# A change to a kernel

A Trainium2 kernel in Tile. Each change is traced through the code before it is run; then its result is given, and at the end why.

## The inputs

From the reference program:

~~~python
D_MODEL = 1024
BATCH = 1
SEQ = 256
DEPTH = 2
N_GROUPS = 4
GROUP_WIDTH = D_MODEL // N_GROUPS
D_MIX = N_GROUPS * GROUP_WIDTH
HEAD_DIM = 64
CHUNK = 64
EPS = 1e-6
MASK_VALUE = -1e30
MIN_POS = 1e-30
HA = GROUP_WIDTH // HEAD_DIM
DK_A = HEAD_DIM
DV_A = HEAD_DIM
HB = GROUP_WIDTH // HEAD_DIM
DK_B = HEAD_DIM // 2
DV_B = HEAD_DIM
GLA_GATE_RANK = 16
GLA_GATE_NORMALIZER = 16.0
HC = GROUP_WIDTH // HEAD_DIM
MLA_Q_RANK = 256
MLA_KV_RANK = 128
MLA_NOPE = 64
MLA_ROPE = 32
MLA_V = HEAD_DIM
ROPE_THETA = 10000.0
Q_BLOCK = 128
HD = GROUP_WIDTH // HEAD_DIM
DK_D = HEAD_DIM
DV_D = HEAD_DIM
GDN_CONV = 4
D_FF = 2816
FFN_CONV = 3
IN_SPLITS = (
    HA * DK_A, HA * DK_A, HA * DV_A, HA * DV_A,
    HB * DK_B, HB * DK_B, HB * DV_B, GLA_GATE_RANK, HB * DV_B,
    MLA_Q_RANK, MLA_KV_RANK, MLA_ROPE,
    HD * DK_D, HD * DK_D, HD * DV_D, HD, HD, HD * DV_D,
)
D_IN = sum(IN_SPLITS)
N_HEADS_A = 4
N_HEADS_B = 4
N_HEADS_C = 4
N_HEADS_D = 4
N_KV_D = 2
IDX_HEADS = 8
def setup_inputs(seed=0):
    out = dict(first_inputs(seed))
    for name, value in second_inputs(seed + 1).items():
        if name != "x":
            out[name + "_2"] = value
    return out
def setup_inputs(seed=0):
    import zlib
    import numpy as np
    out = dict(_drawn_inputs(seed))
    spreads = {}
    factors = {'lambda_k1_2': 4.733,
     'lambda_q2_2': 3.273,
     'lambda_k2_2': 3.541,
     'diff_subln_2': 46.564,
     'sinks_2': 32.013,
     'norm_post_mix_2': 4.28,
     'norm_pre_mlp_2': 4.3,
     'norm_post_mlp_2': 14.652,
     'b_forget_2': 26.36}
    for name, (base, spread) in spreads.items():
        noise = np.random.default_rng([zlib.crc32(name.encode()), seed]).standard_normal(out[name].shape)
        drawn = base * np.exp(spread * noise) if base else spread * noise
        out[name] = jnp.asarray(drawn.astype(out[name].dtype))
    for name, factor in factors.items():
        out[name] = (out[name] * factor).astype(out[name].dtype)
    return out
~~~

## The kernel

This version passes the check below. Parts that the changes do not touch are left out, as marked.

~~~python
import math
from contextlib import ExitStack
import numpy as np
import concourse.bass as bass
import concourse.tile as tile
from concourse import mybir
from concourse._compat import with_exitstack
F = mybir.dt.float32
FR = mybir.dt.float32r
BF = mybir.dt.bfloat16
I32 = mybir.dt.int32
U8 = mybir.dt.uint8
AF = mybir.ActivationFunctionType
OP = mybir.AluOpType
AX = mybir.AxisListType
PSUM = bass.MemoryType.PSUM
D = 1024
S = 256
FF1 = 2816
FF2 = 4096
EPS = 1e-6
NEG = -1e30
ORDER1 = (6, 7, 4, 5, 0, 1, 2, 3)
ORDER2 = (0, 1, 4, 5, 2, 3, 6, 7)
LEVELS = (32, 16, 8, 4, 2, 1)
WMAX = 1088
LOOK = 2
RAW = 3
SPLIT = {"mix": ("asv", ""), "ffn": ("asv", "")}
NPOOL = 2
TAIL = 3
MIXW = (3256, 3404)
def host_constants():
    P = np.arange(128)
    i, j = P[:, None], P[None, :]
    c = {}
    c["ident"] = np.eye(128)
    c["upper"] = np.concatenate([(i <= j), np.ones((128, 128))], 1)
    c["after"] = (i > j)
    m1 = -1.0 * np.concatenate([(i // 2 == j // 2) & (i > j), (i // 2 == j // 2) & (i < j)], 1)
    ms = []
    for s in (2, 4, 8, 16, 32, 64):
        ms.append((i // (2 * s) == j // (2 * s)) & (i // s % 2 == 1) & (j // s % 2 == 0))
    c["causal"] = np.where(j <= i, 0.0, NEG)
    scan = np.ones((128, 256))
    scan[:, ::64] = 0.0
    c["scan"] = scan
    inv1 = (10000.0 ** (-np.arange(0, 32, 2, dtype=np.float64) / 32)).astype(np.float32)
    ang = (np.arange(S, dtype=np.float32)[:, None] * inv1[None]).astype(np.float32).astype(np.float64)
    ang = ang.reshape(2, 128, 16).transpose(1, 0, 2)
    c["cos1"] = np.concatenate([np.cos(ang), np.cos(ang)], 2).reshape(128, 64)
    c["sin1"] = np.concatenate([-np.sin(ang), np.sin(ang)], 2).reshape(128, 64)
    off, n = {}, 0
    for k, v in c.items():
        off[k] = (n, v.shape[1])
        n += v.shape[1]
    f32 = np.concatenate([np.asarray(v, np.float32) for v in c.values()], 1)
    lm = []
    for s in LEVELS:
        jj = np.arange(64)
        lm.append(P[:, None] // s == 2 * (jj // s)[None])
    cm = np.concatenate([np.eye(128), np.where(j <= i, 0.0, NEG), np.where(j > i, 0.0, NEG), m1] + ms, 1)
    cm = np.concatenate(lm + [cm], 1)
    inv = np.concatenate([10000.0 ** (-np.arange(32) / 32.0), 10000.0 ** (-np.arange(16) / 16.0)])
    return np.ascontiguousarray(f32), np.ascontiguousarray(cm, np.float32), np.ascontiguousarray(inv[None], np.float32), off
CF, CM, CI, COFF = host_constants()
SLOTS = {"d": (("d0", 256, 4), ("d1", 1024, 9), ("d2", 2048, 14)),
         "c": (("c0", 256, 3), ("c1", 1024, 12), ("c2", 2048, 12)),
         "a": (("a0", 256, 2), ("a1", 1024, 7), ("a2", 2048, 10)),
         "b": (("c0", 256, 3), ("c1", 1024, 12), ("c2", 2048, 12)),
         "G": (("g2", 2048, 6),)}
SLOTS["m"] = SLOTS["d"]
SLOTS["e"] = (("c0", 256, 3), ("c1", 1024, 12), ("g2", 2048, 6))
GROUP2 = {"dsa": ("d", "d"), "diff": ("c", "c"), "forg": ("a", "a"), "slid": ("e", "e2")}
SLOTS["e2"] = SLOTS["e"]
PLAN2 = ("dsa", "diff", "forg", "slid")
RUN2 = (0, 1, 0, 2, 3, 0, 1, 2, 3)
STAG = {"d": "d", "m": "d", "c": "c", "b": "c", "a": "a", "e": "e", "e2": "e"}
BANKS = {"m": ("pd", "pa"), "d": ("pd", "pd"), "c": ("pc", "pc"), "a": ("pa", "pa"), "b": ("pa", "pa"), "e": ("pa", "pa"), "e2": ("acc", "acc")}
ACCS = ("acc", "acc", "pa", "pa")
NBANK = {"acc": 2, "pd": 2, "pc": 2, "pa": 2}
def _view(shape):
    names = " ".join("abcd"[:len(shape) - 1])
    return f"p ({names}) -> p {names}"
class K:
    def __init__(self, ctx, tc, a):
        self.tc, self.nc, self.a = tc, tc.nc, a
        e = ctx.enter_context
        self.cst = e(tc.tile_pool(name="cst", bufs=1))
        self.wp = e(tc.tile_pool(name="wp", bufs=1))
        self.xp = e(tc.tile_pool(name="xp", bufs=1))
        self.zp = e(tc.tile_pool(name="zp", bufs=1))
        self.sm = e(tc.tile_pool(name="sm", bufs=4))
        self.ps = e(tc.tile_pool(name="ps", bufs=1, space=PSUM))
        self.units, self.made, self.nexti, self.emitted = [], {}, 0, 0
        self.g, self.turn, self.na, self.npool = "m", False, 0, ()
        nc = self.nc
        cf = self.cst.tile([128, CF.shape[1]], F, name="cf")
        nc.sync.dma_start(cf, a["cf"])
        self.cf = cf
        self.cu = self.cst.tile([128, 64 * len(LEVELS)], U8, name="cu")
        self.cb = self.cst.tile([128, CM.shape[1] - 64 * len(LEVELS)], BF, name="cb")
        self.ident = self.c("ident")
        self.identb = self.cb[:, 0:128]
        self.hpi = self.cst.tile([128, 1], F, name="hpi")
        nc.vector.memset(self.hpi, math.pi / 2)
        self.mhalf = self.cst.tile([128, 8], F, name="mhalf")
        nc.vector.memset(self.mhalf, -0.5)
    def masks(self):
        nc = self.nc
        n = 64 * len(LEVELS)
        for dst, o, w in ((self.cb, n, 704), (self.cb, n + 704, 704), (self.cu, 0, n)):
            t = self.wp.tile([128, WMAX], F, name="raw", bufs=RAW)[:, :w]
            nc.sync.dma_start(t, self.a["cm"][:, o:o + w])
            o = o - n if dst is self.cb else o
            nc.vector.tensor_copy(dst[:, o:o + w], t)
    def c(self, name):
        o, n = COFF[name]
        return self.cf[:, o:o + n]
    def acc(self):
        self.na += 1
        return self.bank(ACCS[self.na % len(ACCS)])
    def bank(self, tag):
        return self.ps.tile([128, 512], F, name=tag, tag=tag, bufs=NBANK[tag])
    def pt(self):
        self.turn = not self.turn
        return self.bank(BANKS[self.g][self.turn])
    def acc4(self):
        return [[self.bank("acc"), self.bank("acc")], [self.bank("pc"), self.bank("pc")]]
    def z(self, shape, name, g=None, dt=F, bufs=None):
        e = 2 if dt == BF else 4
        n = math.prod(shape[1:])
        for tag, size, cnt in SLOTS[g or self.g]:
            if n * e <= size:
                t = self.zp.tile([128, size // e], dt, name=name, tag=tag, bufs=cnt)
                return t[:shape[0], :n].rearrange(_view(shape), **dict(zip("abcd", shape[1:])))
        raise AssertionError(name)
    def s(self, n, name, bufs=None, dt=F):
        return self.sm.tile([128, 8], dt, name=name, tag="s" + STAG[self.g], bufs=24)[:, :n]
    def bc_load(self, ap, n, name, g=None):
        t = self.z([128, n], name, g)
        self.nc.sync.dma_start(t, bass.AP(tensor=ap.tensor, offset=ap.offset, ap=[[0, 128], [1, n]]))
        return t
    def col_load(self, ap, rows, name):
        nc = self.nc
        r = self.z([128, 128], "colraw")
        nc.sync.dma_start(r[:rows], bass.AP(tensor=ap.tensor, offset=ap.offset, ap=[[128, rows], [1, 128]]))
        p = self.pt()
        nc.tensor.transpose(p[:, :rows], r[:rows], self.ident[:rows, :rows])
        t = self.z([128, rows], name)
        nc.scalar.activation(t, p[:, :rows], AF.Copy)
        return t
    def rsq(self, ssq, n, mul, add, name="rs"):
        g = self.nc.gpsimd
        m = self.s(n, "rq_m")
        if isinstance(mul, (list, tuple)):
            w = n // len(mul)
            for i, (mu, ad) in enumerate(zip(mul, add)):
                g.tensor_scalar(m[:, i * w:(i + 1) * w], ssq[:, i * w:(i + 1) * w], mu, ad, op0=OP.mult, op1=OP.add)
        else:
            g.tensor_scalar(m, ssq, mul, add, op0=OP.mult, op1=OP.add)
        return self.pow(m, n, name)
    def pow(self, m, n, name="rs"):
        y = self.s(n, name)
        self.nc.gpsimd.tensor_tensor(y, m, self.mhalf[:, :n], OP.pow)
        return y
    def plan(self, key, ap, rows, nk, c0, n):
        for u in range(rows // (128 * nk)):
            self.units.append((key + (u,), ap, u * 128 * nk, nk, c0, n))
    def emit(self, i):
        key, ap, r0, nk, c0, n = self.units[i]
        nc = self.nc
        ld = ap.shape[-1]
        raw = self.wp.tile([128, WMAX], F, name="raw", bufs=RAW)
        h = self.wp.tile([128, WMAX], FR, name="wh", bufs=LOOK + 1)
        l = self.wp.tile([128, WMAX], FR, name="wl", bufs=LOOK + 1)
        src = bass.AP(tensor=ap.tensor, offset=ap.offset + r0 * ld + c0, ap=[[ld, 128], [128 * ld, nk], [1, n]])
        tot = nk * n
        raw, h, l = raw[:, :tot], h[:, :tot], l[:, :tot]
        nc.sync.dma_start(raw.rearrange("p (k n) -> p k n", n=n), src)
        c, s = SPLIT["mix" if ap.shape[-1] in MIXW else "ffn"]
        if "asv"[i % 3] in c:
            nc.scalar.activation(h, raw, AF.Copy)
        else:
            nc.vector.tensor_copy(h, raw)
        e = nc.gpsimd if "asv"[i % 3] in s or i in self.npool else nc.vector
        e.tensor_tensor(l, raw, h.bitcast(F), OP.subtract)
        self.made[i] = (h.rearrange("p (k n) -> p k n", n=n), l.rearrange("p (k n) -> p k n", n=n))
    def unit(self, key):
        i = self.nexti
        assert self.units[i][0] == key, (self.units[i][0], key)
        for j in range(i, min(i + LOOK + 1, len(self.units))):
            if j >= self.emitted:
                self.emit(j)
                self.emitted = j + 1
        self.nexti += 1
        return self.made.pop(i)
    def mm3(self, out, a, b, first, last):
        (ah, al), (bh, bl) = a, b
        t = self.nc.tensor
        t.matmul(out, ah, bh, start=first, stop=False, skip_group_check=True)
        t.matmul(out, ah, bl, start=False, stop=False, skip_group_check=True)
        t.matmul(out, al, bh, start=False, stop=last, skip_group_check=True)
    def tm(self, xT, *blocks):
        xh, xl = xT
        outs = [self.acc(), self.acc()]
        c = 0
        for key, nk, n in blocks:
            for u in range(8 // nk):
                h, l = self.unit(key + (u,))
                for t in range(2):
                    ts = slice(t * 128, t * 128 + 128)
# ... lines 213 to 217 left out
        return outs
    def fm(self, xT, key, out=None):
        xh, xl = xT
        out = (self.acc() if out is None else out).rearrange("p (f t) -> p f t", f=2)
        for u in range(2):
            h, l = self.unit(key + (u,))
            for f in range(2):
                c = slice(f * 128, f * 128 + 128)
                for k in range(4):
                    kk = 4 * u + k
                    self.mm3(out[:, f], (h[:, k, c], l[:, k, c]), (xh[:, kk], xl[:, kk]), kk == 0 and f == 0, kk == 7)
        return out
    def fm_early(self, xT, key):
        nc = self.nc
        xh, xl = xT
        ps = [self.bank("pd")[:, :256], self.bank("pa")[:, :256]]
        for u in range(2):
            h, l = self.unit(key + (u,))
            for t in range(2):
                ts = slice(t * 128, t * 128 + 128)
# ... lines 238 to 247 left out
    def tsplit(self, src, t, hT, lT, k0, nk):
        nc = self.nc
        for g in range(0, nk, 4):
            n = min(4, nk - g)
            p = self.pt().rearrange("p (k i) -> p k i", k=4)
            for k in range(n):
                nc.tensor.transpose(p[:, k], src[:, (g + k) * 128:(g + k + 1) * 128], self.ident)
            o = (slice(None), slice(k0 + g, k0 + g + n), slice(t * 128, t * 128 + 128))
            nc.scalar.activation(hT[o], p[:, :n], AF.Copy)
            nc.vector.tensor_tensor(lT[o], p[:, :n], hT.bitcast(F)[o], OP.subtract)
    def new_xT(self, name="xT", n=8, bufs=1):
        return (self.xp.tile([128, n, 256], FR, name=name + "h", bufs=bufs),
                self.xp.tile([128, n, 256], FR, name=name + "l", bufs=bufs))
# ... lines 261 to 274 left out
    def halves(self, t):
        return [self.x[t][:, 512 * i:512 * i + 512] for i in range(2)]
    def pre_norm(self, gain, t, xT):
        nc = self.nc
        xs = self.halves(t)
        r = self.sum_sq(*xs)
        for hf in range(2):
            xn = self.z([128, 512], "nxn")
            nc.vector.scalar_tensor_tensor(xn, xs[hf], r, gain[hf], op0=OP.mult, op1=OP.mult)
            self.tsplit(xn, t, xT[0], xT[1], 4 * hf, 4)
    def post_norm(self, accs, gain, t):
        nc = self.nc
        r = self.sum_sq(*accs[t], True)
        ys = []
        for hf in range(2):
            y = self.z([128, 512], "ny")
            nc.vector.tensor_tensor(y, accs[t][hf], gain[hf], OP.mult)
            ys.append(y)
        for y, x in zip(ys, self.halves(t)):
            nc.vector.scalar_tensor_tensor(x, y, r, x, op0=OP.mult, op1=OP.add)
    def norms(self, accs, post, pre):
        xT = None if pre is None else self.new_xT()
        for t in range(2):
            self.g = "da"[t]
            if accs is not None:
                self.post_norm(accs, post, t)
            if pre is not None:
                self.pre_norm(pre, t, xT)
        self.g = "m"
        return xT
    def big_out(self, xT, key, order=range(8)):
        accs = self.acc4()
        steps = [(xT[0][:, kk], xT[1][:, kk], key + (kk, 0)) for kk in order]
        self.down(accs, steps, True, True)
        return accs
    def down(self, accs, steps, first, last):
        n = len(steps)
        tail = min(n, TAIL) if last else 0
# ... lines 313 to 318 left out
        units = [self.unit(s[2]) for s in steps[n - tail:]]
# ... lines 320 to 322 left out
    def down_step(self, accs, t, x, unit, first, last):
        xh, xl = x[:2]
        h, l = unit
        ts = slice(t * 128, t * 128 + 128)
        for hf in range(2):
            q = slice(hf * 512, hf * 512 + 512)
            self.mm3(accs[t][hf], (xh[:, ts], xl[:, ts]), (h[:, 0, q], l[:, 0, q]), first, last)
    @staticmethod
    def weave(*gens):
        gens = list(gens)
        while gens:
            for g in list(gens):
                try:
                    next(g)
                except StopIteration:
                    gens.remove(g)
    @staticmethod
    def phases(gens, order):
        for n, i in enumerate(order):
            if i in order[n + 1:]:
                next(gens[i])
            else:
                for _ in gens[i]:
                    pass
    def mix_out(self, m, t, y):
        self.tsplit(y, t, self.mT[0], self.mT[1], 2 * m, 2)
    def head_norm(self, src, gate, m, t, mul=1.0 / 64, add=EPS):
        nc = self.nc
        sq = self.z([128, 4, 64], "hn_sq")
        nc.scalar.activation(sq, src, AF.Square)
        ssq = self.s(4, "hn_ssq")
        nc.vector.tensor_reduce(ssq, sq, AX.X, OP.add)
        r = self.rsq(ssq, 4, mul, add)
        y = self.z([128, 4, 64], "hn_y")
        nc.vector.tensor_tensor(y, src, r[:, :, None].to_broadcast([128, 4, 64]), OP.mult)
        o = self.z([128, 256], "hn_o")
        nc.vector.tensor_tensor(o, y.rearrange("p a b -> p (a b)"), gate, OP.mult)
        self.mix_out(m, t, o)
    def softmax_av(self, t, scores, v, scale, sinkrow=None, raw=False):
        nc = self.nc
        nk = 128 * (t + 1)
        sums = self.s(4, "sm_sum")
        P = []
# ... lines 366 to 395 left out
    def av(self, t, P, v):
        nc = self.nc
        PT = []
# ... lines 399 to 414 left out
    def causal_mm(self, bv, t, start=True):
        cm = self.cb[:, 128:256]
        self.nc.tensor.matmul(bv[:, :, t * 128:t * 128 + 128], self.identb,
                              cm[:, None, :].to_broadcast([128, 2, 128]), start=start, stop=False,
                              skip_group_check=True)
    def one_head(self, q, dk):
        nc = self.nc
        out = []
        for j in range(2):
            y = self.z([128, 2, 256], "gl_q")
            nc.gpsimd.memset(y, 0.0)
            for c in range(2):
                h = 2 * j + c
                r = slice(h * dk % 128, h * dk % 128 + dk)
                nc.gpsimd.tensor_copy(y[r, c], q[r, h * dk // 128])
            out.append(y)
        return out
    def gla(self, nft, b, qm, k, v, finish, g):
# ... lines 433 to 435 left out
        A = [self.z([128, 4, 128], "gl_a") for _ in range(2)]
# ... lines 437 to 445 left out
        for lv, s in enumerate((128, 64) + LEVELS):
            E = self.z([128, nft, 256], "gl_e", g)
# ... lines 448 to 466 left out
            R = self.z([128, 2, 2, 128], "gl_r", g)
# ... lines 468 to 476 left out
            if s == 128:
# ... lines 478 to 480 left out
                X = self.z([128, 4, 128], "gl_x")
                nc.scalar.activation(X, p.rearrange("p j h i -> p (j h) i"), AF.Copy)
                continue
            M = 64 if s == 64 else 128
# ... lines 485 to 500 left out
        for t in range(2):
# ... lines 502 to 507 left out
            yield
    def mixer_a(self, l, xT):
        nc, a = self.nc, self.a
        self.g = "a"
        pq = self.fm(xT, ("aq", l))
        pf = self.fm(xT, ("af", l))
        sh = [128, 2, 256]
        sg = self.z(sh, "a_t")
        nc.scalar.activation(sg, pq, AF.Tanh, scale=0.5)
        q = self.z(sh, "a_q")
        nc.vector.scalar_tensor_tensor(q, sg, 1.0, pq, op0=OP.add, op1=OP.mult)
        e = self.z(sh, "a_t")
        nc.scalar.activation(e, pf, AF.Abs)
        nc.scalar.activation(e, e, AF.Exp, scale=-1.0)
        nc.scalar.activation(e, e, AF.Ln, bias=1.0)
        f = self.z(sh, "a_t")
        nc.vector.scalar_tensor_tensor(f, pf, 0.0, e, op0=OP.min, op1=OP.subtract)
        k = self.z(sh, "a_k")
        nc.vector.tensor_tensor(k, f, pf, OP.subtract)
        nc.scalar.activation(k, k, AF.Exp)
        if l:
            nc.scalar.activation(f, f, AF.Exp)
            for ft in range(2):
                lb, om = self.lb[:, ft:ft + 1], self.omlb[:, ft:ft + 1]
                nc.vector.tensor_scalar(f[:, ft], f[:, ft], om, lb, op0=OP.mult, op1=OP.add)
                nc.vector.tensor_scalar(k[:, ft], k[:, ft], om, None, op0=OP.mult)
            lo, hi = 2.0 ** -60, 2.0 ** 60
            nc.vector.tensor_scalar(f, f, 1e-30, None, op0=OP.max)
            f2 = self.z(sh, "a_t")
            nc.vector.tensor_scalar(f2, f, hi, 1.0, op0=OP.mult, op1=OP.min)
            nc.vector.tensor_scalar(f, f, lo, None, op0=OP.max)
            nc.scalar.activation(f, f, AF.Ln)
            nc.scalar.activation(f2, f2, AF.Ln)
            nc.vector.tensor_tensor(f, f, f2, OP.add)
        else:
            nc.vector.tensor_scalar(f, f, math.log(1e-30), None, op0=OP.max)
        b = self.z(sh, "a_b")
        for ft in range(2):
            nc.vector.tensor_tensor_scan(b[:, ft], self.c("scan"), f[:, ft], 0.0, OP.mult, OP.add)
        ps = self.tm(xT, (("ag", l), 2, 512))
        v = []
        g = []
        ng = self.half_gain(a["hgrn_norm_g"][l])
        for t in range(2):
            vt = self.z([128, 256], "a_v")
            nc.scalar.activation(vt, ps[t][:, :256], AF.Copy)
            v.append(vt)
            gs = self.z([128, 256], "a_g")
            nc.scalar.activation(gs, ps[t][:, 256:512], AF.Tanh, scale=0.5)
            gv = gs.rearrange("p (h d) -> p h d", h=4)
            nc.vector.scalar_tensor_tensor(gv, gv, 1.0, ng[:, None, :].to_broadcast([128, 4, 64]), op0=OP.add, op1=OP.mult)
            g.append(gs)
        qm = self.one_head(q, 64)
        yield
        self.g = "a"
        self.weave(self.gla(2, b, qm, k, lambda t: v[t], lambda t, o: self.head_norm(o, g[t], 0, t, add=256 * EPS), "G"))
    def mixer_b(self, l, xT):
        nc, a = self.nc, self.a
        self.g = "b"
        p = self.fm(xT, ("bqk", l))
        q = self.z([128, 1, 256], "b_q")
        k = self.z([128, 1, 256], "b_k")
        nc.scalar.activation(q[:, 0], p[:, 0], AF.Copy, scale=32 ** -0.5)
        nc.scalar.activation(k[:, 0], p[:, 1], AF.Copy)
        pv = [self.acc(), self.acc()]
        pc = self.pt()
        xh, xl = xT
        for u in range(2):
            h, lo = self.unit(("bc", l, u))
            for j in range(4):
                self.mm3(pc[:16, :256], (h[:, j, 256:272], lo[:, j, 256:272]), (xh[:, 4 * u + j], xl[:, 4 * u + j]),
                         u + j == 0, u + j == 4)
            for t in range(2):
                ts = slice(t * 128, t * 128 + 128)
                for j in range(4):
                    kk = 4 * u + j
                    self.mm3(pv[t][:, :256], (xh[:, kk, ts], xl[:, kk, ts]), (h[:, j, :256], lo[:, j, :256]), kk == 0, kk == 7)
        for u in range(2):
            h, lo = self.unit(("bg", l, u))
            for t in range(2):
                ts = slice(t * 128, t * 128 + 128)
                for j in range(4):
                    kk = 4 * u + j
                    self.mm3(pv[t][:, 256:512], (xh[:, kk, ts], xl[:, kk, ts]), (h[:, j], lo[:, j]), kk == 0, kk == 7)
        code = self.z([16, 256], "b_code")
        nc.scalar.activation(code, pc[:16, :256], AF.Copy)
        wg = self.z([16, 128], "b_wg")
        nc.sync.dma_start(wg, a["gla_w_gk2"][l])
        bg = self.col_load(a["gla_b_gk"][l], 1, "b_bg")
        pg = self.pt()[:, :256]
        nc.tensor.matmul(pg, wg, code, start=True, stop=True)
        x = self.z([128, 256], "b_x")
        nc.vector.tensor_scalar(x, pg, bg, None, op0=OP.add)
        e = self.z([128, 256], "b_e")
        nc.scalar.activation(e, x, AF.Abs)
        nc.scalar.activation(e, e, AF.Exp, scale=-1.0)
        nc.scalar.activation(e, e, AF.Ln, bias=1.0)
        nc.vector.tensor_scalar(x, x, 0.0, 1.0 / 16, op0=OP.min, op1=OP.mult)
        nc.vector.scalar_tensor_tensor(x, e, -1.0 / 16, x, op0=OP.mult, op1=OP.add)
        b = self.z([128, 1, 256], "b_b")
        nc.vector.tensor_tensor_scan(b[:, 0], self.c("scan"), x, 0.0, OP.mult, OP.add)
        v, g = [], []
        ng = self.half_gain(a["gla_norm_g"][l])
        for t in range(2):
            vt = self.z([128, 256], "a_v")
            nc.scalar.activation(vt, pv[t][:, :256], AF.Copy)
            v.append(vt)
            g.append(self.silu_gate(pv[t][:, 256:512], ng))
        qm = self.one_head(q, 32)
        yield
        self.g = "d"
        self.weave(self.gla(1, b, qm, k, lambda t: v[t], lambda t, o: self.head_norm(o, g[t], 1, t), "d"))
    def half_gain(self, ap):
        r = self.bc_load(ap, 64, "ngain")
        t = self.z([128, 64], "ngain")
        self.nc.gpsimd.tensor_scalar(t, r, 0.5, None, op0=OP.mult)
        return t
    def silu_gate(self, src, ng):
        nc = self.nc
        gs = self.z([128, 256], "a_g")
        nc.scalar.activation(gs, src, AF.Tanh, scale=0.5)
        nc.vector.scalar_tensor_tensor(gs, gs, 1.0, src, op0=OP.add, op1=OP.mult)
        gv = gs.rearrange("p (h d) -> p h d", h=4)
        nc.gpsimd.tensor_tensor(gv, gv, ng[:, None, :].to_broadcast([128, 4, 64]), OP.mult)
        return gs
    def mixer_c(self, l, xT):
        nc, a = self.nc, self.a
        self.g = "c"
# ... lines 636 to 649 left out
        def prep(t):
# ... lines 651 to 698 left out
            yield
        self.weave(prep(0), prep(1))
        yield
        self.g = "c"
# ... lines 703 to 707 left out
        def attend(t):
            def scores(bv, heads):
                self.causal_mm(bv, t)
                for i, h in enumerate(heads):
                    nc.tensor.matmul(bv[:, i], qT[t][:, h], kT[h // 2][:, h % 2, :128 * (t + 1)], start=False,
                                     stop=i == 1, skip_group_check=True)
            o, rs = yield from self.softmax_av(t, scores, lambda h, kt: V[kt][:, h], 96 ** -0.5)
            self.attn_out(o, rs, 2, t)
        self.weave(attend(0), attend(1))
    def attn_out(self, o, rs, m, t):
        y = self.z([128, 256], "hn_o")
        self.nc.vector.tensor_tensor(y.rearrange("p (h d) -> p h d", h=4), o,
                                     rs[:, :, None].to_broadcast([128, 4, 64]), OP.mult)
        self.mix_out(m, t, y)
    def rope(self, out, x, cos, sin, H, half):
        nc = self.nc
        w = 2 * half
        t1 = self.z([128, H * w], "rp1").rearrange("p (h d) -> p h d", h=H)
        t2 = self.z([128, H * w], "rp2").rearrange("p (h d) -> p h d", h=H)
        bcst = lambda c, a0, a1: c[:, None, a0:a1].to_broadcast([128, H, a1 - a0])
        nc.vector.tensor_tensor(t1, x, bcst(cos, 0, w), OP.mult)
        nc.vector.tensor_tensor(t2[:, :, :half], x[:, :, half:], bcst(sin, 0, half), OP.mult)
        nc.vector.tensor_tensor(t2[:, :, half:], x[:, :, :half], bcst(sin, half, w), OP.mult)
        nc.gpsimd.tensor_tensor(out, t1, t2, OP.add)
    def mixer_d(self, l, xT):
# ... lines 733 to 736 left out
        for g, key in enumerate(("dq", "dk", "dv")):
# ... lines 738 to 754 left out
        U, SL = self.c("upper")[:, :128], self.c("after")
        bc4 = lambda x, n: x[:, :, None].to_broadcast([128, 4, n])
        st = [{}, {}]
        def prep(t):
# ... lines 759 to 786 left out
            L = self.z([128, 4, 128], "d_L")
# ... lines 788 to 837 left out
            MT = self.z([128, 4, 128], "d_MT")
            AT = self.z([128, 4, 128], "d_AT")
            o["AT"], o["MT"] = AT, MT
            for par in range(2):
# ... lines 842 to 847 left out
                nc.gpsimd.affine_select(out=MT[:, par::2], in_=MT[:, par::2], pattern=[[0, 2], [1, 128]],
                                        compare_op=OP.is_gt, fill=0.0, base=0, channel_multiplier=-1)
        self.weave(prep(0), prep(1))
        yield
        self.g = "d"
        T, V = [None] * 2, [None] * 2
        m1, ms = self.cb[:, 384:640], self.cb[:, 640:]
        mb = lambda m: m[:, None, :].to_broadcast([128, 4, 128])
        four = lambda: self.pt().rearrange("p (h i) -> p h i", h=4)
        for t in range(2):
            MT = st[t]["MT"]
# ... lines 859 to 867 left out
        for lv in range(6):
            X = [None] * 2
# ... lines 870 to 889 left out
        TV = V
        V = lambda t, h: TV[t][:, h]
# ... lines 892 to 898 left out
        for h in range(4):
            nc.tensor.matmul(po[:, h], st[0]["AT"][:, h], v0[:, h], start=True, stop=True)
        self.head_norm(po, st[0]["gate"], 3, 0)
        kd2 = self.z([128, 4, 2, 64], "d_kd2")
        for i in range(2):
# ... lines 904 to 923 left out
        nc.scalar.activation(v1, pu, AF.Copy)
        po = self.pt()[:, :256].rearrange("p (h d) -> p h d", h=4)
        for h in range(4):
            nc.tensor.matmul(po[:, h], st[1]["qeT"][:, 2 + h // 2], Sp[:, h], start=True, stop=False)
            nc.tensor.matmul(po[:, h], st[1]["AT"][:, h], v1[:, h], start=False, stop=True)
        self.head_norm(po, st[1]["gate"], 3, 1)
    def plan_first(self, l):
        a = self.a
        w = a["w_in"][l]
        for key, nk, c, n in (("dq", 4, 2224, 256), ("dk", 4, 2480, 256), ("dv", 4, 2736, 256), ("dz", 4, 2992, 264),
                              ("aq", 4, 0, 256), ("af", 4, 256, 256), ("ag", 2, 512, 512),
                              ("bqk", 4, 1024, 256), ("bc", 4, 1280, 272), ("bg", 4, 1552, 256),
                              ("c", 2, 1808, 416)):
            self.plan((key, l), w, D, nk, c, n)
        for kk in ORDER1:
            self.plan(("out", l, kk), a["w_out"][l, kk * 128:kk * 128 + 128], 128, 1, 0, D)
        np_ = FF1 // 256
        for p in range(np_ + 1):
            if p < np_:
                self.plan(("gate", l, p), a["ffn_w_gate"][l], D, 4, p * 256, 256)
                self.plan(("up", l, p), a["ffn_w_up"][l], D, 4, p * 256, 256)
            if p:
                self.plan(("down", l, p - 1), a["ffn_w_down"][l, (p - 1) * 256:p * 256], 256, 1, 0, D)
    def first_ffn(self, l, xT):
        nc, a = self.nc, self.a
        cw = self.col_load(a["ffn_conv_w"][l], 66, "f_cw")
        np_ = FF1 // 256
        accs = self.acc4()
        g = {}
        for p in range(np_ + 1):
            if p < np_:
                pg = self.fm(xT, ("gate", l, p), self.pt()) if p else self.fm_early(xT, ("gate", l, p))
                c = self.z([128, 2, 256], "f_c")
                for f in range(2):
                    w = lambda j: cw[:, j * 22 + 2 * p + f:j * 22 + 2 * p + f + 1]
                    nc.scalar.activation(c[:, f], pg[:, f], AF.Copy, scale=w(2))
                    for d in (1, 2):
                        nc.vector.scalar_tensor_tensor(c[:, f, d:], pg[:, f, :256 - d], w(2 - d), c[:, f, d:],
                                                       op0=OP.mult, op1=OP.add)
                nc.scalar.activation(c, c, AF.Gelu_apprx_tanh)
                pu = self.fm(xT, ("up", l, p), self.pt()) if p else self.fm_early(xT, ("up", l, p))
                y = self.z([128, 2, 256], "f_y")
                nc.vector.tensor_tensor(y, c, pu, OP.mult)
                gh = self.z([128, 2, 256], "f_h", dt=FR)
                nc.scalar.activation(gh, y, AF.Copy)
                gl = self.z([128, 2, 256], "f_l", dt=FR)
                nc.vector.tensor_tensor(gl, y, gh.bitcast(F), OP.subtract)
                g[p] = (gh, gl)
            if p and p != np_ - 1:
                self.down(accs, [(g[q][0][:, k], g[q][1][:, k], ("down", l, q, k)) for q in sorted(g) if q < p for k in range(2)],
                          p == 1, p == np_)
                g = {q: v for q, v in g.items() if q >= p}
        return accs
    def gains(self, ap):
        return [self.bc_load(ap[512 * i:512 * i + 512], 512, "gain") for i in range(2)]
    def first_layer(self, l, last):
        nc, a = self.nc, self.a
        xT = self.norms(last[0], last[1], self.gains(a["pre_mix_g"][l]))
        self.mT = self.new_xT("mT")
        self.phases((self.mixer_d(l, xT), self.mixer_a(l, xT), self.mixer_b(l, xT), self.mixer_c(l, xT)), (0, 1, 2, 3, 0, 3, 1, 2))
        self.g = "m"
        g2 = self.gains(a["post_mix_g"][l])
        accs = self.big_out(self.mT, ("out", l), ORDER1)
        xT = self.norms(accs, g2, self.gains(a["pre_ffn_g"][l]))
        g4 = self.gains(a["post_ffn_g"][l])
        return self.first_ffn(l, xT), g4
    def lower_bounds(self):
        nc = self.nc
        r = self.col_load(self.a["hgrn_lb_logits"], 4, "lbr")
# ... lines 993 to 1005 left out
        self.lb = self.cst.tile([128, 2], F, name="lb")
# ... lines 1007 to 1009 left out
        self.omlb = self.cst.tile([128, 2], F, name="omlb")
        nc.vector.tensor_scalar(self.omlb, self.lb, -1.0, 1.0, op0=OP.mult, op1=OP.add)
    def rope_tables(self):
        nc = self.nc
        pi_ = self.z([128, 2], "rt_pi", dt=I32)
        p = self.a["positions_2"]
        nc.sync.dma_start(pi_, bass.AP(tensor=p.tensor, offset=p.offset, ap=[[1, 128], [128, 2]]))
# ... lines 1017 to 1026 left out
        nc.vector.tensor_scalar(k, k2, -12582912.0, None, op0=OP.add)
        c1, c2 = 6.25, 17.0 / 512
        for c in (c1, c2, 2 * math.pi - c1 - c2):
            nc.vector.scalar_tensor_tensor(ang, k, -c, ang, op0=OP.mult, op1=OP.add)
        nc.vector.tensor_scalar(ang, ang, 3.1415925, -3.1415925, op0=OP.min, op1=OP.max)
# ... lines 1032 to 1037 left out
        for w, o, n in ((64, 0, 32), (32, 32, 16)):
            ct = self.cst.tile([128, 2, w], F, name=f"rc{w}")
            st = self.cst.tile([128, 2, w], F, name=f"rs{w}")
# ... lines 1041 to 1044 left out
    def plan_second(self, l):
        a = self.a
        w = a["w_in_2"][l]
        blocks = {"dsa": (("2vi", 2, 512, 512), ("2iw", 2, 1024, 328), ("2qk", 2, 0, 512)),
                  "diff": (("2c", 2, 2124, 512), ("2cv", 4, 2636, 256)),
                  "forg": (("2bq", 4, 1352, 256), ("2bk", 4, 1608, 256), ("2bv", 4, 1864, 260)),
                  "slid": (("2d", 2, 2892, 512),)}
        for mixer in PLAN2:
            for key, nk, c, n in blocks[mixer]:
                self.plan((key, l), w, D, nk, c, n)
        for kk in ORDER2:
            self.plan(("2out", l, kk), a["w_out_2"][l, kk * 128:kk * 128 + 128], 128, 1, 0, D)
        np_ = FF2 // 256
        for p in range(np_ + 1):
            if p < np_:
                self.plan(("2up", l, p), a["w_mlp_up_2"][l], D, 4, p * 256, 256)
            if p:
                self.plan(("2down", l, p - 1), a["w_mlp_down_2"][l, (p - 1) * 256:p * 256], 256, 1, 0, D)
        self.plan(("2pp", l), a["w_ple_proj_2"][l], 256, 1, 0, D)
        for kk in range(8):
            self.plan(("2pg", l, kk), a["w_ple_gate_2"][l, kk * 128:kk * 128 + 128], 128, 1, 0, D)
    def padded(self, w, name):
        out = [self.z([128, 2, 256], name) for _ in range(128 // w)]
        for y in out:
            self.nc.gpsimd.memset(y, 0.0)
        return out
    def pad_copy(self, dst, src, w, ts=slice(None)):
        for c, y in enumerate(dst):
            r = slice(c * w, c * w + w)
            self.nc.scalar.activation(y[r, :, ts], src[r], AF.Copy)
    def heads_T(self, src, n, dst, t):
# ... lines 1076 to 1079 left out
        for g in range(0, n, 2):
# ... lines 1081 to 1083 left out
            if isinstance(y, list):
                self.pad_copy(y, p[:, g:g + m], 128 // len(y), ts)
            else:
                nc.scalar.activation(y[:, :m, ts], p[:, g:g + m], AF.Copy)
    def rope_heads(self, src, H, w, t, name):
        y = self.z([128, H * w], name)
        c, s = self.rt[w]
        self.rope(y.rearrange("p (h d) -> p h d", h=H), src.rearrange("p (h d) -> p h d", h=H), c[:, t], s[:, t], H, w // 2)
        return y
    def dsa(self, l, xT):
        nc = self.nc
        self.g = GROUP2["dsa"][0]
        qT, kT = qkT = [self.padded(64, "2_qz"), self.z([128, 2, 256], "2_qkT")]
        iT = [self.padded(64, "2_iz"), self.padded(64, "2_iz"), self.z([128, 2, 256], "2_iT")]
# ... lines 1098 to 1119 left out
        def choose(t):
# ... lines 1121 to 1123 left out
            for h0 in range(0, 8, per):
# ... lines 1125 to 1131 left out
                for i, h in enumerate(hl):
                    if h0 + i == 0:
                        nc.vector.tensor_scalar(sc, rl[:, i], iw[t][:, h:h + 1], None, op0=OP.mult)
                    else:
                        nc.vector.scalar_tensor_tensor(sc, rl[:, i], iw[t][:, h:h + 1], sc, op0=OP.mult, op1=OP.add)
                yield
            d = sc[:, t * 128:t * 128 + 128]
            nc.vector.tensor_tensor(d, d, self.c("causal"), OP.add)
            for i in range(8):
# ... lines 1141 to 1143 left out
                yield
            sb = self.z([128, 256], "2_sb", dt=BF)[:, :nk]
            nc.vector.tensor_scalar(sb, sc, -2e38, NEG, op0=OP.is_gt, op1=OP.mult)
            sbs[t] = sb
        yield
        self.g = GROUP2["dsa"][1]
        self.weave(choose(0), choose(1))
        def attend(t):
            nk = 128 * (t + 1)
            sb = sbs[t]
            def scores(bv, heads):
                nc.tensor.matmul(bv, self.identb, sb[:, None, :].to_broadcast([128, 2, nk]), start=True, stop=False,
                                 skip_group_check=True)
                self.causal_mm(bv, t, start=False)
                for i, h in enumerate(heads):
                    nc.tensor.matmul(bv[:, i], qT[h % 2][:, h // 2, t * 128:t * 128 + 128], kT[:, h // 2, :nk],
                                     start=False, stop=i == 1, skip_group_check=True)
            o, rs = yield from self.softmax_av(t, scores, lambda h, kt: V[kt][:, h * 64:h * 64 + 64], 64 ** -0.5)
            self.attn_out(o, rs, 0, t)
# ... lines 1163 to 1194 left out
            def scores(bv, heads):
                self.causal_mm(bv, t)
                for i, h in enumerate(heads):
                    f = [x[:, h:h + 1].to_broadcast([128, 128]) for x in lf]
                    nc.tensor.matmul(bv[:, i], f[0], U1[:, :nk], start=False, stop=False, skip_group_check=True)
                    if t:
                        nc.tensor.matmul(bv[:, i, 128:], f[1], U1[:, :128], start=False, stop=False, skip_group_check=True)
                    nc.tensor.matmul(bv[:, i], qT[h % 2][:, h // 2, t * 128:t * 128 + 128], kT[:, h // 2, :nk],
                                     start=False, stop=i == 1, skip_group_check=True)
# ... lines 1204 to 1206 left out
    def differential(self, l, xT):
# ... lines 1208 to 1227 left out
        V = []
# ... lines 1229 to 1237 left out
                def scores(bv, heads):
                    self.causal_mm(bv, t)
                    for i, h in enumerate(heads):
                        hm = 2 * h + m
                        nc.tensor.matmul(bv[:, i], qT[hm % 4][:, hm // 4, t * 128:t * 128 + 128], kT[:, hm // 4, :nk],
                                         start=False, stop=i == 1, skip_group_check=True)
# ... lines 1244 to 1256 left out
    def sliding(self, l, xT):
# ... lines 1258 to 1262 left out
        V = []
# ... lines 1264 to 1280 left out
            def scores(bv, heads):
                self.causal_mm(bv, t)
                if t:
                    nc.tensor.matmul(bv[:, :, :128], self.identb, wm[:, None, :].to_broadcast([128, 2, 128]),
                                     start=False, stop=False, skip_group_check=True)
                for i, h in enumerate(heads):
                    nc.tensor.matmul(bv[:, i], qT[h % 2][:, h // 2, t * 128:t * 128 + 128], kT[:, h // 2, :nk],
                                     start=False, stop=i == 1, skip_group_check=True)
# ... lines 1289 to 1294 left out
    def second_layer(self, l, last):
        nc, a = self.nc, self.a
        xT = self.norms(last[0], last[1], self.gains(a["norm_pre_mix_2"][l]))
        self.mT = self.new_xT("mT")
        mixers = {"dsa": self.dsa, "diff": self.differential, "forg": self.forgetting, "slid": self.sliding}
        self.phases([mixers[m](l, xT) for m in PLAN2], RUN2)
        self.g = "m"
        g2 = self.gains(a["norm_post_mix_2"][l])
        accs = self.big_out(self.mT, ("2out", l), ORDER2)
        xT = self.norms(accs, g2, self.gains(a["norm_pre_mlp_2"][l]))
# ... lines 1305 to 1313 left out
        for p in range(np_ + 1):
            if p < np_:
                pu = self.fm(xT, ("2up", l, p), self.pt()) if p > 1 else self.fm_early(xT, ("2up", l, p))
                r = self.z([128, 2, 256], "f_c")
                nc.scalar.activation(r, pu, AF.Relu)
                y = self.z([128, 2, 256], "f_y")
                nc.scalar.activation(y, r, AF.Square)
                gh = self.z([128, 2, 256], "f_h", dt=FR)
                nc.scalar.activation(gh, y, AF.Copy)
                gl = self.z([128, 2, 256], "f_l", dt=FR)
                nc.vector.tensor_tensor(gl, y, gh.bitcast(F), OP.subtract)
                g[p] = (gh, gl)
# ... lines 1326 to 1339 left out
        xT = self.new_xT("mT")
# ... lines 1341 to 1355 left out
    def run(self, out, layers=(("f", 0), ("f", 1), ("s", 0), ("s", 1))):
        nc = self.nc
        self.x = []
        for t in range(2):
            xt = self.xp.tile([128, D], F, name=f"x{t}")
# ... lines 1361 to 1363 left out
        for b, l in layers:
            (self.plan_first if b == "f" else self.plan_second)(l)
        self.lower_bounds()
        self.rope_tables()
        last = None, None
        for b, l in layers:
            last = (self.first_layer if b == "f" else self.second_layer)(l, last)
        if last[0] is not None:
            self.norms(*last, None)
        for t in range(2):
            nc.sync.dma_start(out[0, t * 128:t * 128 + 128], self.x[t])
@with_exitstack
def tile_hybrid(ctx: ExitStack, tc: tile.TileContext, ins, out, **kw):
    K(ctx, tc, ins).run(out, **kw)
_INS = ['x', 'w_in', 'w_out', 'pre_mix_g', 'post_mix_g', 'pre_ffn_g', 'post_ffn_g', 'hgrn_lb_logits', 'hgrn_norm_g',
# ... lines 1379 to 1383 left out
def kernel(**inputs):
    import concourse.bacc as _bacc
    from concourse.bass_utils import run_bass_kernel_spmd as _run
    nc = _bacc.Bacc("TRN2", target_bir_lowering=False, num_devices=1)
    arrays, aps = {}, {}
    for name in _INS:
        a = np.ascontiguousarray(inputs[name])
        arrays[f"in_{name}_dram"] = a
        aps[name] = nc.dram_tensor(f"in_{name}_dram", a.shape, mybir.dt.from_np(a.dtype), kind="ExternalInput").ap()
    for name, a in (("cf", CF), ("cm", CM), ("ci", CI)):
        arrays[f"in_{name}_dram"] = a
        aps[name] = nc.dram_tensor(f"in_{name}_dram", a.shape, mybir.dt.from_np(a.dtype), kind="ExternalInput").ap()
    out = nc.dram_tensor("out_0_dram", (1, S, D), F, kind="ExternalOutput").ap()
    with tile.TileContext(nc) as tc:
        tile_hybrid(tc, aps, out)
    r = _run(nc, [arrays], core_ids=[0])
    return r.results[0]["out_0_dram"]
~~~

## The check

Each version is built for the chip and then run in the instruction-level simulator with its race detector on. The run must end, and the outputs must be finite and agree with the reference within bounds. A version can fail by a data race, a semaphore race, a deadlock, NaN or inf, wrong values, a read of memory that it has not written, or a refusal by the build. The simulator fills memory that was never written with NaN and refuses most reads of bytes that still belong to an earlier tile. Tile gives a tile its slot at its first write; tiles of one tag take their slots in the order in which the code first writes them, while other ready work may be reordered; a deadlock over slots is found when the kernel is built.

## Change 1, to the kernel above

~~~diff
--- before.py
+++ after.py
@@ -26,6 +26,8 @@
 WMAX = 1088
 LOOK = 2
 RAW = 3
+WB = 3
+NSMALL = 16
 SPLIT = {"mix": ("asv", ""), "ffn": ("asv", "")}
 NPOOL = 2
 TAIL = 3
@@ -64,17 +66,20 @@
     inv = np.concatenate([10000.0 ** (-np.arange(32) / 32.0), 10000.0 ** (-np.arange(16) / 16.0)])
     return np.ascontiguousarray(f32), np.ascontiguousarray(cm, np.float32), np.ascontiguousarray(inv[None], np.float32), off
 CF, CM, CI, COFF = host_constants()
-SLOTS = {"d": (("d0", 256, 4), ("d1", 1024, 9), ("d2", 2048, 14)),
-         "c": (("c0", 256, 3), ("c1", 1024, 12), ("c2", 2048, 12)),
-         "a": (("a0", 256, 2), ("a1", 1024, 7), ("a2", 2048, 10)),
-         "b": (("c0", 256, 3), ("c1", 1024, 12), ("c2", 2048, 12)),
+SLOTS = {"d": (("d0", 256, 4), ("d1", 1024, 8), ("d2", 2048, 11)),
+         "c": (("c0", 256, 3), ("c1", 1024, 11), ("c2", 2048, 9)),
+         "a": (("a0", 256, 2), ("a1", 1024, 7), ("a2", 2048, 7)),
+         "b": (("c0", 256, 3), ("c1", 1024, 11), ("c2", 2048, 9)),
          "G": (("g2", 2048, 6),)}
 SLOTS["m"] = SLOTS["d"]
-SLOTS["e"] = (("c0", 256, 3), ("c1", 1024, 12), ("g2", 2048, 6))
+SLOTS["e"] = (("c0", 256, 3), ("c1", 1024, 11), ("g2", 2048, 6))
 GROUP2 = {"dsa": ("d", "d"), "diff": ("c", "c"), "forg": ("a", "a"), "slid": ("e", "e2")}
 SLOTS["e2"] = SLOTS["e"]
-PLAN2 = ("dsa", "diff", "forg", "slid")
-RUN2 = (0, 1, 0, 2, 3, 0, 1, 2, 3)
+PLAN2 = ("dsa", "diff", "slid", "forg")
+GB = ("b", "b")
+PLAN1 = ("d", "b", "a", "c")
+RUN1 = (0, 1, 0, 2, 1, 3, 3, 2)
+RUN2 = (0, 1, 0, 2, 1, 3, 0, 2, 3)
 STAG = {"d": "d", "m": "d", "c": "c", "b": "c", "a": "a", "e": "e", "e2": "e"}
 BANKS = {"m": ("pd", "pa"), "d": ("pd", "pd"), "c": ("pc", "pc"), "a": ("pa", "pa"), "b": ("pa", "pa"), "e": ("pa", "pa"), "e2": ("acc", "acc")}
 ACCS = ("acc", "acc", "pa", "pa")
@@ -93,6 +98,7 @@
         self.sm = e(tc.tile_pool(name="sm", bufs=4))
         self.ps = e(tc.tile_pool(name="ps", bufs=1, space=PSUM))
         self.units, self.made, self.nexti, self.emitted = [], {}, 0, 0
+        self.tails = set()
         self.g, self.turn, self.na, self.npool = "m", False, 0, ()
         nc = self.nc
         cf = self.cst.tile([128, CF.shape[1]], F, name="cf")
@@ -136,7 +142,7 @@
                 return t[:shape[0], :n].rearrange(_view(shape), **dict(zip("abcd", shape[1:])))
         raise AssertionError(name)
     def s(self, n, name, bufs=None, dt=F):
-        return self.sm.tile([128, 8], dt, name=name, tag="s" + STAG[self.g], bufs=24)[:, :n]
+        return self.sm.tile([128, 8], dt, name=name, tag="s" + STAG[self.g], bufs=NSMALL)[:, :n]
     def bc_load(self, ap, n, name, g=None):
         t = self.z([128, n], name, g)
         self.nc.sync.dma_start(t, bass.AP(tensor=ap.tensor, offset=ap.offset, ap=[[0, 128], [1, n]]))
@@ -167,13 +173,17 @@
     def plan(self, key, ap, rows, nk, c0, n):
         for u in range(rows // (128 * nk)):
             self.units.append((key + (u,), ap, u * 128 * nk, nk, c0, n))
+    def tail(self):
+        n = len(self.units)
+        self.tails.update(range(n - TAIL, n))
     def emit(self, i):
         key, ap, r0, nk, c0, n = self.units[i]
         nc = self.nc
         ld = ap.shape[-1]
         raw = self.wp.tile([128, WMAX], F, name="raw", bufs=RAW)
-        h = self.wp.tile([128, WMAX], FR, name="wh", bufs=LOOK + 1)
-        l = self.wp.tile([128, WMAX], FR, name="wl", bufs=LOOK + 1)
+        tag, bufs, w = ("t", TAIL, D) if i in self.tails else ("w", WB, WMAX)
+        h = self.wp.tile([128, w], FR, name="wh", tag=tag + "h", bufs=bufs)
+        l = self.wp.tile([128, w], FR, name="wl", tag=tag + "l", bufs=bufs)
         src = bass.AP(tensor=ap.tensor, offset=ap.offset + r0 * ld + c0, ap=[[ld, 128], [128 * ld, nk], [1, n]])
         tot = nk * n
         raw, h, l = raw[:, :tot], h[:, :tot], l[:, :tot]
@@ -615,8 +625,8 @@
             g.append(self.silu_gate(pv[t][:, 256:512], ng))
         qm = self.one_head(q, 32)
         yield
-        self.g = "d"
-        self.weave(self.gla(1, b, qm, k, lambda t: v[t], lambda t, o: self.head_norm(o, g[t], 1, t), "d"))
+        self.g = GB[0]
+        self.weave(self.gla(1, b, qm, k, lambda t: v[t], lambda t, o: self.head_norm(o, g[t], 1, t), GB[1]))
     def half_gain(self, ap):
         r = self.bc_load(ap, 64, "ngain")
         t = self.z([128, 64], "ngain")
@@ -930,13 +940,16 @@
     def plan_first(self, l):
         a = self.a
         w = a["w_in"][l]
-        for key, nk, c, n in (("dq", 4, 2224, 256), ("dk", 4, 2480, 256), ("dv", 4, 2736, 256), ("dz", 4, 2992, 264),
-                              ("aq", 4, 0, 256), ("af", 4, 256, 256), ("ag", 2, 512, 512),
-                              ("bqk", 4, 1024, 256), ("bc", 4, 1280, 272), ("bg", 4, 1552, 256),
-                              ("c", 2, 1808, 416)):
-            self.plan((key, l), w, D, nk, c, n)
+        blocks = {"d": (("dq", 4, 2224, 256), ("dk", 4, 2480, 256), ("dv", 4, 2736, 256), ("dz", 4, 2992, 264)),
+                  "a": (("aq", 4, 0, 256), ("af", 4, 256, 256), ("ag", 2, 512, 512)),
+                  "b": (("bqk", 4, 1024, 256), ("bc", 4, 1280, 272), ("bg", 4, 1552, 256)),
+                  "c": (("c", 2, 1808, 416),)}
+        for mixer in PLAN1:
+            for key, nk, c, n in blocks[mixer]:
+                self.plan((key, l), w, D, nk, c, n)
         for kk in ORDER1:
             self.plan(("out", l, kk), a["w_out"][l, kk * 128:kk * 128 + 128], 128, 1, 0, D)
+        self.tail()
         np_ = FF1 // 256
         for p in range(np_ + 1):
             if p < np_:
@@ -944,6 +957,7 @@
                 self.plan(("up", l, p), a["ffn_w_up"][l], D, 4, p * 256, 256)
             if p:
                 self.plan(("down", l, p - 1), a["ffn_w_down"][l, (p - 1) * 256:p * 256], 256, 1, 0, D)
+        self.tail()
     def first_ffn(self, l, xT):
         nc, a = self.nc, self.a
         cw = self.col_load(a["ffn_conv_w"][l], 66, "f_cw")
@@ -980,7 +994,8 @@
         nc, a = self.nc, self.a
         xT = self.norms(last[0], last[1], self.gains(a["pre_mix_g"][l]))
         self.mT = self.new_xT("mT")
-        self.phases((self.mixer_d(l, xT), self.mixer_a(l, xT), self.mixer_b(l, xT), self.mixer_c(l, xT)), (0, 1, 2, 3, 0, 3, 1, 2))
+        mixers = {"a": self.mixer_a, "b": self.mixer_b, "c": self.mixer_c, "d": self.mixer_d}
+        self.phases([mixers[m](l, xT) for m in PLAN1], RUN1)
         self.g = "m"
         g2 = self.gains(a["post_mix_g"][l])
         accs = self.big_out(self.mT, ("out", l), ORDER1)
@@ -1054,15 +1069,18 @@
                 self.plan((key, l), w, D, nk, c, n)
         for kk in ORDER2:
             self.plan(("2out", l, kk), a["w_out_2"][l, kk * 128:kk * 128 + 128], 128, 1, 0, D)
+        self.tail()
         np_ = FF2 // 256
         for p in range(np_ + 1):
             if p < np_:
                 self.plan(("2up", l, p), a["w_mlp_up_2"][l], D, 4, p * 256, 256)
             if p:
                 self.plan(("2down", l, p - 1), a["w_mlp_down_2"][l, (p - 1) * 256:p * 256], 256, 1, 0, D)
+        self.tail()
         self.plan(("2pp", l), a["w_ple_proj_2"][l], 256, 1, 0, D)
         for kk in range(8):
             self.plan(("2pg", l, kk), a["w_ple_gate_2"][l, kk * 128:kk * 128 + 128], 128, 1, 0, D)
+        self.tail()
     def padded(self, w, name):
         out = [self.z([128, 2, 256], name) for _ in range(128 // w)]
         for y in out:
@@ -1394,7 +1412,7 @@
         arrays[f"in_{name}_dram"] = a
         aps[name] = nc.dram_tensor(f"in_{name}_dram", a.shape, mybir.dt.from_np(a.dtype), kind="ExternalInput").ap()
     out = nc.dram_tensor("out_0_dram", (1, S, D), F, kind="ExternalOutput").ap()
-    with tile.TileContext(nc) as tc:
+    with tile.TileContext(nc, schedule_with_timeline_sim=True) as tc:
         tile_hybrid(tc, aps, out)
     r = _run(nc, [arrays], core_ids=[0])
     return r.results[0]["out_0_dram"]
~~~

### Trace

1. The diff in order.
- New constants `WB = 3` and `NSMALL = 16`.
- `SLOTS` is cut: d1 9→8, d2 14→11, c1 12→11, c2 12→9, a2 10→7. g2, a1 and the `*0` tags keep their counts.
- `PLAN2` becomes dsa, diff, slid, forg. `GB`, `PLAN1` and `RUN1` are new, and `RUN2` is altered.
- `self.tails` is added, and `s()` has 16 buffers per tag.
- `tail()` marks the last three planned units. `emit` puts those in tags `th`/`tl` (3 × 1024 fp32) and the others in `wh`/`wl` (3 × 1088).
- `mixer_b` runs its gla in group "b" (tags c0–c2, bank pa) instead of "d" (d tags, bank pd).
- `plan_first`, `first_layer` and `plan_second` follow the new lists, and `plan_first` and `plan_second` call `tail()`.
- `TileContext` gets `schedule_with_timeline_sim=True`.

2. Do the unit plan and the phase order still agree? `unit` asserts `self.units[i][0] == key`. `RUN1 = (0, 1, 0, 2, 1, 3, 3, 2)` over d, b, a, c gives d1, b1, d2, a1, b2, c1, c2, a2. The first visits run in the order d, b, a, c, which is `PLAN1`. The printed `unit` calls of a and b stand before their `yield`. Each index appears twice, and the last visit drains its generator. `RUN2` visits dsa three times and the others twice, as before, with first visits dsa, diff, slid, forg, equal to `PLAN2`. No assertion fires on the printed lines. The unit calls of c, d and the second-layer mixers are partly left out.

3. Do tail units fit 1024 columns, and do they match what `down` holds? After `("out", l, kk)` the last three units are kk = 1, 2, 3 in `ORDER1`, each with nk = 1 and n = 1024. In the first FFN, np_ = 11. The p = 10 trip plans gate, up and then down 9 (u = 0, 1); p = 11 plans down 10 (u = 0, 1). The last three are down 9 u1, down 10 u0 and down 10 u1, all 1024 wide. At p = 11 `first_ffn` passes four steps (q = 9 and 10, k = 0 and 1), and `steps[n - tail:]` with tail 3 picks the same three. In the second FFN the marked ones are 2down 14 u1 and 2down 15 u0, u1; the last three 2pg units are also 1024 wide. `raw[:, :tot], h[:, :tot]` therefore stays inside the tile.

4. Can the weight tags deadlock? Non-tail units rotate through three slots and `unit` looks two ahead, so where units are taken one at a time, at most the current unit and two later ones are wanted. While three tails are held in th/tl, look-ahead units go to wh/wl, which is looser than sharing three slots. Two tail groups are apart by many units: 2pp (2) plus five 2pg units in the closest case. The earlier tail is consumed in program order before the next is emitted. This closes.

5. Space, since the cuts pay for the tails. Added: 6 × 4096 = 24576 B. Removed: d 1024 + 6144, c 1024 + 6144, a 6144, small tiles 4 × 8 × 32 = 1024; together 21504. Net growth is 3072 B.
Printed old total: cst 4096 + 384 + 2816 + 128 + 1536 = 8960; wp 13056 + 26112 = 39168; xp 8192 + 16384 + 16384 = 40960; zp 38912 + 37632 + 28160 + 12288 = 116992; sm 3072. The sum is 209152, and the new sum is 212224.
The Trainium skill's SBUF page leaves 224 − 16, about 208 KiB (about 212,800 B), per partition. That leaves about 600 B, unless a left-out line allocates outside the pools' listed tags.

6. PSUM rotation: `acc()` walks `ACCS`, so changing mixer order changes banks. Could `mixer_b` have both `pv` in pa and `pc` from `pt()` in pa as well, three live on two banks? b previously came after d and a, and a takes 1 + 1 + 2 = 4 accs, a whole turn of `ACCS`. Removing a from in front of b leaves b on the same phase whatever d takes. If d takes five, layer 0 gives b na = 6, 7, 8, so `pv` is pa and acc; `pc` is the second pa once `p` is copied out. Layer 1 gives 20, 21, 22, so `pv` is acc and pa. Both fit.
a moves by three: 9–12 is acc, pa, pa, acc, and 23–26 is pa, acc, acc, pa. It calls no `pt()` while these are open, so it fits too. c keeps its phase.

7. In the second layer forg takes what looks like four accs (two `fm` blocks and one wide block) and slid two. slid keeps its phase and forg shifts by two. With printed-block counts its value pair lands on pa, acc rather than acc, pa: still one pa. The bodies are partly left out.

8. b's gla in bank pa: BANKS gives ("pa", "pa"), two buffers, like the ("pd", "pd") it replaces, and a's gla already runs in pa. b's `pv`, `pc` and `pg` are read out before its `yield`, and a1's `ps` before a's. Nothing printed holds pa across b2.

9. b's gla in the c tags. c1 holds b, k, two v and two g: six of 11. E with nft = 1 is 1024 B and sits there during the levels; `head_norm` needs three (sq, y, o) later. c2 holds two qm, two A, X and R: six of 9. c1/c2 of the first layer start only after b2 is drained, so mixer c does not overlap. Lines of gla are left out, but a's gla gives a bound: its E and R share six g2 slots.

10. a2 with seven slots is the tightest. In a's first phase the peak is q, k, b and the two qm. In gla: b, k, two qm, two A, X, exactly seven, since E and R go to g2. `q` ends with `one_head`. a1 needs two v, two g and two at once in `head_norm` (y and o; sq is read before y is written): six of its unchanged seven. A further 2048 B tile in the left-out gla lines would deadlock, but none is printed.

11. d2 with 11: `dsa` holds 2 + 1 + 2 + 2 + 1 = 8, leaving three, which matches rope's y, t1, t2 if these are 2048 B. `first_ffn` holds two gains, four f_h/f_l at p = 10, and c and y, eight in all. `norms` holds four gains plus a few. c2 in differential holds about five (four padded q and one k) out of nine. prep, softmax_av and mixer_c are left out, as are their small tiles against 16.

12. slid shares c1 with diff. In the old `RUN2` slid's first phase also preceded diff's end, so that overlap is not new. Its second phase on e2 (acc banks) comes after dsa ends, and forg's accs are read out in forg's first phase by the printed order.

13. `schedule_with_timeline_sim` changes only ordering among ready work; dependencies remain Tile's own, so no race follows. Whether the builder takes that keyword is not settled by the printed lines.

14. Weighing: no certain fault was found. The riskiest new use is a2 at exactly seven, closed by `"G"` in `self.gla(2, b, qm, k, ..., "G")`, which sends E and R to g2. A deadlock in left-out code ranks next, then space with about 600 B spare. The forecast is a pass.

Verdict before the run: it passes the check (chance of passing: 71 in 100).

### Result

The version passed the check.

## Why change 1 passed

A near version deadlocked:

~~~text
DeadlockException: Deadlock detected!
Tile 2_r_9048 (needed by I-9054, InstTensorTensor from kernel.py::737) is waiting for a slot of tag 'd2' of pool 'zp' (bufs=10); all of that tag's slots are held by 2_iT_8748, 2_iz_8740, 2_iz_8741, 2_iz_8744, 2_iz_8745, 2_qkT_8739, 2_qz_8735, 2_qz_8736, rp1_9049, rp2_9050.
Tile wh_10263 (needed by I-10266, InstActivation from kernel.py::189) is waiting for a slot of tag 'wh' (without tag= or offset=, a tile's tag is its name) of pool 'wp' (bufs=3); all of that tag's slots are held by wh_10245, wh_9632, wh_9650.
[cut]
~~~

From that version to this one (the hunks that bear on the fault; 6 others are left out):

~~~diff
--- before.py
+++ after.py
@@ -66,5 +67,5 @@
     return np.ascontiguousarray(f32), np.ascontiguousarray(cm, np.float32), np.ascontiguousarray(inv[None], np.float32), off
 CF, CM, CI, COFF = host_constants()
-SLOTS = {"d": (("d0", 256, 4), ("d1", 1024, 8), ("d2", 2048, 10)),
+SLOTS = {"d": (("d0", 256, 4), ("d1", 1024, 8), ("d2", 2048, 11)),
          "c": (("c0", 256, 3), ("c1", 1024, 11), ("c2", 2048, 9)),
          "a": (("a0", 256, 2), ("a1", 1024, 7), ("a2", 2048, 7)),
~~~

A place with no slot to spare is tag `d2` in `dsa`. `qT, kT` and `iT` make two `2_qz`, one `2_qkT`, four `2_iz` and one `2_iT`: eight tiles of 2048 bytes kept for the later phases. `rope_heads` then asks for `y` (`2_r`), and `rope` writes `rp1` and `rp2` before `nc.gpsimd.tensor_tensor(out, t1, t2, OP.add)`, the first write of `2_r`. `rp1` and `rp2` are freed only after that add has read them, so eleven slots are needed at once.

The near version had `("d2", 2048, 10)`. Its message lists exactly those eight tiles plus `rp1_9049` and `rp2_9050` as holders, and `2_r_9048` as the waiter. `("d2", 2048, 11)` gives that write its slot, with none over for this moment; the kernel before the change had 14.

The deciding rule, from the check's account of Tile and the message, is that a tile takes its slot at its first write and keeps it until its last use, read or write, is done. The `wh_10263` wait in the message is likely a consequence of the same stall; the message does not prove that, and it is cut. The deadlock is found in the build, so nothing reached a chip. The other tight tags were counted as sufficient and the simulator pass agrees.

The trace in hindsight. The forecast was right. Step 11 decided it: eight `dsa` tiles plus `y`, `t1` and `t2` make eleven, the count the message shows. Its condition "if these are 2048 B" is settled, since `2_r`, `rp1` and `rp2` all stand in `d2`.

Step 10 is false in "a2 with seven slots is the tightest": by step 11's own count `d2` is just as tight, 8 + 3 of 11. Step 14 followed it and named a2 instead of `d2`.

The other numbers recount: 212224 bytes against about 212,800, and the bank phases of step 6. Steps 7, 9, 11 and 12 leaned on left-out lines of `forgetting`, `gla`, `prep` and others. The pass settles that the space and the seven a2 slots suffice and that the builder takes `schedule_with_timeline_sim`.

To carry over. When a change cuts a tag's slot count, add the tiles held across phases to every temporary that must still be live at the first write of a helper's output, as with `2_r` beside `rp1` and `rp2`, and compare that sum with the new count.
